# A change to a kernel

A Trainium2 kernel in Tile for eight cores. Each change is traced through the code before it is run; then its result is given, and at the end why.

## The inputs

From the reference program:

~~~python
D_MODEL = 1024
BATCH = 1
SEQ = 128
DEPTH = 1
DEC_BATCH = 1
DEC_SEQ = 256
PAST_LEN = 128
GRID_W = 64
D_CONV = D_MODEL
D_RNN = D_MODEL
N_RNN_HEADS = 8
RNN_HEAD_DIM = D_RNN // N_RNN_HEADS
CONV_MIX_W = 3
CONV_MIX_LEFT = 1
RNN_CONV_W = 4
RNN_CONV_LEFT = 2
RG_C = 8.0
N_GROUPS = 4
EXPERTS_PER_GROUP = 8
N_EXPERTS = N_GROUPS * EXPERTS_PER_GROUP
TOP_K = 2
D_EXPERT = 512
EPS = 1e-6
D_IN = 3 * D_CONV + 2 * D_RNN + 2 * D_MODEL
IN_SPLITS = (D_CONV, 2 * D_CONV, 3 * D_CONV, 3 * D_CONV + D_RNN, 3 * D_CONV + 2 * D_RNN,
             3 * D_CONV + 2 * D_RNN + D_MODEL)
F32 = jnp.float32
kernel_name = 'hybrid_conv_rglru_hmoe_diffusion_step'
~~~

The reference program's inputs, by name, type and shape, before any split over the cores:

~~~text
x_prompt: bfloat16 [1, 128, 1024]
x_sample: bfloat16 [1, 256, 1024]
state_rnn: bfloat16 [1, 1, 2, 1024]
c: bfloat16 [1, 1024]
c_ctx: bfloat16 [1024]
w_ada: bfloat16 [1, 1024, 6144]
b_ada: bfloat16 [1, 6144]
g_norm1: bfloat16 [1, 1024]
g_norm2: bfloat16 [1, 1024]
w_in: bfloat16 [1, 1024, 7168]
conv_w: bfloat16 [1, 3, 1024]
w_conv_out: bfloat16 [1, 1024, 1024]
rnn_conv_w: bfloat16 [1, 4, 1024]
rnn_conv_b: bfloat16 [1, 1024]
w_gate_a: bfloat16 [1, 2, 8, 128, 128]
b_gate_a: bfloat16 [1, 2, 1024]
w_gate_x: bfloat16 [1, 2, 8, 128, 128]
b_gate_x: bfloat16 [1, 2, 1024]
lam: bfloat16 [1, 2, 1024]
w_rnn_out: bfloat16 [1, 1024, 1024]
w_o: bfloat16 [1, 1024, 1024]
w_router_group: bfloat16 [1, 1024, 4]
b_router_group: bfloat16 [1, 4]
w_router_expert: bfloat16 [1, 1024, 32]
b_router_expert: bfloat16 [1, 32]
w1: bfloat16 [1, 32, 1024, 512]
w3: bfloat16 [1, 32, 1024, 512]
w2: bfloat16 [1, 32, 512, 1024]
g_final: bfloat16 [1024]
~~~

## The kernel

This version passes the check below. Lines that stand in the diff are not repeated here, as marked.

~~~python
import contextlib
import concourse.bass as bass
from concourse import mybir
F32 = mybir.dt.float32
BF = mybir.dt.bfloat16
F16 = mybir.dt.float16
I32 = mybir.dt.int32
ALU = mybir.AluOpType
ACT = mybir.ActivationFunctionType
AX = mybir.AxisListType
G = [list(range(8))]
EIGHT = ("core_a", "core_b", "hbm")
T = 384
CAP = 64
EPS = 1e-6
def input_shard_spec():
    last2 = (None, None, EIGHT)
    return {
        "c": (None, EIGHT),
        "c_ctx": (EIGHT,),
        "w_ada": (None, EIGHT, None),
        "conv_w": last2,
        "rnn_conv_w": last2,
        "rnn_conv_b": (None, EIGHT),
        "w_gate_a": (None, None, EIGHT, None, None),
        "w_gate_x": (None, None, EIGHT, None, None),
        "b_gate_a": last2,
        "b_gate_x": last2,
        "lam": last2,
# ... lines 30 to 35 stand in the diff
    V, S, P, PE, SP = nc.vector, nc.scalar, nc.gpsimd, nc.tensor, nc.sync
    with contextlib.ExitStack() as st:
        sb = st.enter_context(tc.sbuf_pool(name="sb", bufs=1))
        ps = st.enter_context(tc.psum_pool(name="ps", bufs=8))
        def tile(shape, dt, name):
            if name in OFF_E:
                return pe.tile(list(shape), dt, name=name, offset=OFF_E[name])
            if name in OFF_R:
                return pr.tile(list(shape), dt, name=name, offset=OFF_R[name])
# ... lines 45 to 52 stand in the diff
            OFF_E[f"hT{k_}"] = 20480 + 768 * k_
# ... lines 54 to 130 stand in the diff
        P.memset(ident[:], 1.0)
        P.affine_select(out=ident[:], in_=ident[:], compare_op=ALU.is_equal, fill=0.0, base=0,
                        pattern=[[-1, 128]], channel_multiplier=1)
        identb = tile([128, 128], BF, "identb")
        P.tensor_copy(identb[:], ident[:])
        tri = tile([128, 128], BF, "tri")
        P.memset(tri[:], 1.0)
        P.affine_select(out=tri[:], in_=tri[:], compare_op=ALU.is_gt, fill=0.0, base=0,
# ... lines 139 to 146 stand in the diff
        P.memset(one1[:], 1.0 + 2.0 ** -23)
# ... lines 148 to 158 stand in the diff
        V.tensor_mul(sil[:], sg[:], cT[:])
        s4 = tile([128, 4], F16, "s4")
        V.tensor_copy(s4[:, 0:2], sil[:])
        V.tensor_sub(s4[:, 2:4], sil[:], s4[:, 0:2])
        pa = bank("pa")
        for j in range(16):
            PE.matmul(pa[:, 4 * j:4 * j + 4], wada[:, 128 * j:128 * j + 128], s4[:], start=True, stop=True)
        m1s = tile([128, 32], F32, "m1s")
        V.tensor_reduce(m1s[:], pa[:, 0:64].rearrange("p (j h c) -> p j c h", h=2, c=2), AX.X, ALU.add)
        m1r = tile([128, 8, 32], F32, "m1r")
        with tc.collective(replica_groups=G, shared_outs=[m1r[:]], sems=1) as cc:
            n = cc.remote_dma_broadcast_einops(m1r[:], m1s[:], remote_sem=cc.sems[0], repeat="R p f -> S p R f")
# ... lines 171 to 180 stand in the diff
        ex = tile([128, 2], F32, "ex")
        S.activation(ex[:], la[:], ACT.Exp, scale=-1.0)
        up = tile([128, 2], F32, "up")
        V.tensor_scalar_add(up[:], ex[:], 1.0)
        lnu = tile([128, 2], F32, "lnu")
        S.activation(lnu[:], up[:], ACT.Ln)
        dd = tile([128, 2], F32, "dd")
        V.tensor_scalar(dd[:], up[:], -1.0, 1e-30, ALU.add, ALU.max)
        V.reciprocal(dd[:], dd[:])
        V.tensor_mul(lnu[:], lnu[:], ex[:])
        V.tensor_mul(lnu[:], lnu[:], dd[:])
        nsp = tile([128, 2], F32, "nsp")
# ... lines 193 to 209 stand in the diff
            V.tensor_scalar_mul(dhi[:, t, :], ident[:], rstd[:, t:t + 1])
            V.scalar_tensor_tensor(dlo[:, t, :], ident[:], rstd[:, t:t + 1], dhi[:, t, :], ALU.mult, ALU.subtract)
        hT = [tile([128, T], F16, f"hT{k}") for k in range(8)]
        for k in range(8):
            px = bank("px")
            for t in range(3):
                xs = x[:, t, 128 * k:128 * k + 128]
                PE.matmul(px[:, 128 * t:128 * t + 128], xs, dhi[:, t, :], start=True, stop=False)
                PE.matmul(px[:, 128 * t:128 * t + 128], xs, dlo[:, t, :], start=False, stop=True)
            S.activation(hT[k][:, 0:128], px[:, 0:128], ACT.Identity, bias=mod1[:, k, 0:1], scale=A1[:, k, 0:1])
            V.tensor_scalar(hT[k][:, 128:384], px[:, 128:384], A1[:, k, 1:2], mod1[:, k, 1:2], ALU.mult, ALU.add)
        def seg(s):
            p = bank(f"u{s}")
            for k in range(8):
                PE.matmul(p[:, 0:T], win[s][:, k, :], hT[k][:], start=k == 0, stop=k == 7)
            return p
        xp = tile([128, 389], F32, "xp")
        P.memset(xp[:], 0.0)
        pxr = seg(3)
        S.copy(xp[:, 2:130], pxr[:, 0:128])
        S.copy(xp[:, 132:388], pxr[:, 128:384])
        xc = tile([128, 386], F32, "xc")
        V.tensor_scalar(xc[:], xp[:, 0:386], par[:, 3:4], par[:, 7:8], ALU.mult, ALU.add)
# ... lines 233 to 246 stand in the diff
        S.copy(cs[:], pc[:, 0:T])
        cvp = tile([128, 390], F32, "cvp")
        P.memset(cvp[:], 0.0)
        pv = seg(2)
        def rows4(ap):
            return ap.rearrange("p (r c) -> p r c", r=4)
        V.tensor_mul(cvp[:, 1:129], pv[:, 0:128], cs[:, 0:128])
        V.tensor_mul(cvp[:, 130:390].rearrange("p (r c) -> p r c", r=4)[:, :, 0:64], rows4(pv[:, 128:384]),
                     rows4(cs[:, 128:384]))
        cvo = tile([128, 388], F32, "cvo")
        V.tensor_scalar_mul(cvo[:], cvp[:, 0:388], par[:, 0:1])
        for k in range(1, 3):
            V.scalar_tensor_tensor(cvo[:], cvp[:, k:k + 388], par[:, k:k + 1], cvo[:], ALU.mult, ALU.add)
        pbb = seg(0)
        V.tensor_mul(za[:, 0:128], pbb[:, 0:128], cvo[:, 0:128])
        cvo_s = cvo[:, 129:388]
        for q in range(4):
            V.tensor_mul(za[:, 128 + 64 * q:192 + 64 * q], pbb[:, 128 + 64 * q:192 + 64 * q],
                         cvo[:, 129 + 65 * q:193 + 65 * q])
        ZA = tile([128, 8, T], F16, "ZA")
        with tc.collective(replica_groups=G, shared_outs=[ZA[:]], sems=1) as cc:
# ... lines 268 to 298 stand in the diff
            cc.wait_inc(cc.sems[0], n, acquire=[ZB[:]])
        pma = seg(5)
        sa = tile([128, T], F32, "sa")
        S.activation(sa[:], pma[:, 0:T], ACT.Sigmoid)
        pmb = seg(6)
        sbm = tile([128, T], F32, "sbm")
        S.activation(sbm[:], pmb[:, 0:T], ACT.Sigmoid)
        pa2 = bank("pa2")
# ... lines 307 to 313 stand in the diff
        m2r = tile([128, 8, 64], F32, "m2r")
        with tc.collective(replica_groups=G, shared_outs=[m2r[:]], sems=1) as cc:
            n = cc.remote_dma_broadcast_einops(m2r[:], m2s[:], remote_sem=cc.sems[0], repeat="R p f -> S p R f")
# ... lines 317 to 325 stand in the diff
            P.tensor_copy(o[:, :, 0:16], src[:, :, 0:1].to_broadcast([128, 8, 16]))
            P.tensor_copy(o[:, :, 16:48], src[:, :, 1:2].to_broadcast([128, 8, 32]))
            return o
        g1e = expand(mod2[:, 0], "g1e")
        B2e = expand(mod2[:, 1], "B2e")
        A2e = expand(A2[:], "A2e")
# ... lines 332 to 338 stand in the diff
        for R in range(8):
            PE.matmul(pya[:, 0:T], wco[:, R, :], ZA[:, R, :], start=R == 0, stop=R == 7)
        pyb = bank("pyb")
        for R in range(8):
            PE.matmul(pyb[:, 0:T], wro[:, R, :], ZB[:, R, 0:T], start=R == 0, stop=R == 7)
        V.tensor_mul(sa[:], sa[:], pya[:, 0:T])
# ... lines 345 to 359 stand in the diff
        sto = tile([8, 2, 128], BF, "sto")
# ... lines 361 to 371 stand in the diff
            return t[:].rearrange("p k t -> p (k t)")
# ... lines 373 to 384 stand in the diff
        S.activation(rs2[:], lr2[:], ACT.Exp, scale=-0.5)
        h2 = tile([128, 8, 48], F32, "h2")
        V.tensor_mul(f(h2), f(x2), f(A2e))
        V.tensor_mul(h2[:], h2[:], rs2[:].unsqueeze(1).to_broadcast([128, 8, 48]))
        V.tensor_add(f(h2), f(h2), f(B2e))
        h2h = tile([128, 8, 48], F16, "h2h")
        V.tensor_copy(f(h2h), f(h2))
        h2l = tile([128, 8, 48], F16, "h2l")
        V.tensor_sub(f(h2l), f(h2), f(h2h))
        prt = bank("prt")
        wrv = wr[:, :, 4:36].rearrange("p k (g s) -> p k s g", s=8)
        for c0, c1, get in ((0, 4, lambda k: wr[:, k, 0:4]), (4, 36, lambda k: wrv[:, k])):
            for k in range(8):
                PE.matmul(prt[0:48, c0:c1], h2h[:, k, :], get(k), start=k == 0, stop=False)
                PE.matmul(prt[0:48, c0:c1], h2l[:, k, :], get(k), start=False, stop=False)
            bview = br[:, 0:4] if c0 == 0 else br[:, 4:36].rearrange("o (g s) -> o s g", s=8)
            PE.matmul(prt[0:48, c0:c1], onesb[0:1, 0:48], bview, start=False, stop=True)
        h2t = tile([48, 1024], F16, "h2t")
        for hh in range(2):
            pt = bank("pt")
            for k in range(4):
                PE.matmul(pt[0:48, 128 * k:128 * k + 128], h2h[:, 4 * hh + k, :], ident[:], start=True, stop=True)
            S.copy(h2t[:, 512 * hh:512 * hh + 512], pt[0:48, :])
        H2 = tile([128, 3, 1024], F16, "H2")
        with tc.collective(replica_groups=G, shared_outs=[H2[:]], sems=1) as cc:
            n = 0
            for t in range(3):
                n += cc.remote_dma_broadcast_einops(H2[:, t, :], h2t[16 * t:16 * t + 16, :], remote_sem=cc.sems[0],
                                                    repeat="R i f -> S (R i) f")
            cc.wait_inc(cc.sems[0], n, acquire=[H2[:]])
        L = tile([48, 36], F32, "L")
        V.tensor_copy(L[:], prt[0:48, 0:36])
        gmax = tile([48, 2], F32, "gmax")
        V.tensor_reduce(gmax[:, 0:1], L[:, 0:4], AX.X, ALU.max)
        V.tensor_scalar_mul(gmax[:, 1:2], gmax[:, 0:1], -1.0)
        eg = tile([48, 4], F32, "eg")
        se = tile([48, 1], F32, "se")
        S.activation(eg[:], L[:, 0:4], ACT.Exp, bias=gmax[:, 1:2], accum_out=se[:, 0:1])
        pen = tile([48, 4], F32, "pen")
        V.tensor_scalar(pen[:], L[:, 0:4], gmax[:, 0:1], -1.0, ALU.is_equal, ALU.add)
        lem = tile([48, 8, 4], F32, "lem")
        V.scalar_tensor_tensor(lem[:], pen[:].unsqueeze(1).to_broadcast([48, 8, 4]), 1e30,
                               L[:, 4:36].rearrange("p (s g) -> p s g", g=4), ALU.mult, ALU.add)
        lemf = lem[:].rearrange("p s g -> p (s g)")
        top = tile([48, 8], F32, "top")
        V.max(top[:], lemf)
        dl = tile([48, 1], F32, "dl")
        V.tensor_sub(dl[:], top[:, 1:2], top[:, 0:1])
        e2 = tile([48, 1], F32, "e2")
        S.activation(e2[:], dl[:], ACT.Exp)
        den = tile([48, 1], F32, "den")
        V.scalar_tensor_tensor(den[:], e2[:], 1.0, se[:], ALU.add, ALU.mult)
        gw = tile([48, 2], F32, "gw")
        V.reciprocal(gw[:, 0:1], den[:])
        V.tensor_mul(gw[:, 1:2], gw[:, 0:1], e2[:])
        gt = tile([48, 32], F32, "gt")
        gt2 = tile([48, 32], F32, "gt2")
        V.tensor_scalar(gt[:], lemf, top[:, 0:1], gw[:, 0:1], ALU.is_equal, ALU.mult)
        V.tensor_scalar(gt2[:], lemf, top[:, 1:2], gw[:, 1:2], ALU.is_equal, ALU.mult)
        V.tensor_add(gt[:], gt[:], gt2[:])
        GT = tile([128, 3, 4], F32, "GT")
        with tc.collective(replica_groups=G, shared_outs=[GT[:]], sems=1) as cc:
            n = 0
            for t in range(3):
                n += cc.remote_dma_broadcast_einops(GT[:, t, :], gt[16 * t:16 * t + 16, :], remote_sem=cc.sems[0],
                                                    rearrange="R i (S g) -> S (R i) g")
            cc.wait_inc(cc.sems[0], n, acquire=[GT[:]])
        mk = tile([128, 3, 4], BF, "mk")
        V.tensor_scalar(mk[:], GT[:], 0.0, None, ALU.is_gt)
        cum = tile([128, 2, 4], BF, "cum")
        V.tensor_copy(cum[:, 0], mk[:, 0])
        V.tensor_add(cum[:, 1], mk[:, 0], mk[:, 1])
        ppos = bank("ppos")
        mkf = mk[:].rearrange("p t e -> p (t e)")
        PE.matmul(ppos[:, 0:12], tri[:], mkf, start=True, stop=False)
        PE.matmul(ppos[:, 4:12], onesb[:], cum[:].rearrange("p t e -> p (t e)"), start=False, stop=True)
        v = tile([128, 3, 4], F32, "v")
        vf = v[:].rearrange("p t e -> p (t e)")
        V.scalar_tensor_tensor(vf, ppos[:, 0:12], 1.0, mkf, ALU.add, ALU.mult)
        pcnt = bank("pcnt")
        ctot = tile([128, 4], BF, "ctot")
        V.tensor_add(ctot[:], cum[:, 1], mk[:, 2])
        PE.matmul(pcnt[0:1, 0:4], onesb[:, 0:1], ctot[:], start=True, stop=True)
        cmax = tile([1, 1], F32, "cmax")
        V.tensor_reduce(cmax[:], pcnt[0:1, 0:4], AX.X, ALU.max)
        ci = tile([1, 1], I32, "ci")
        V.tensor_copy(ci[:], cmax[:])
# ... lines 472 to 480 stand in the diff
            hg = tile([128, 8, 4, CAP], F16, "hg")
            for k in range(8):
                pgt = bank("pgt")
                for t in range(3):
                    PE.matmul(pgt[:, 0:256], H2[:, t, 128 * k:128 * k + 128], oh[:, t].rearrange("p e s -> p (e s)"),
                              start=t == 0, stop=t == 2)
                if k % 2:
                    S.copy(hg[:, k].rearrange("p e s -> p (e s)"), pgt[:, 0:256])
                else:
                    V.tensor_copy(hg[:, k].rearrange("p e s -> p (e s)"), pgt[:, 0:256])
            og = tile([128, 2, T], F16, "og")
            Y = tile([128, 2, 1024], F16, "Y")
            for q in range(2):
                pog = bank("pog")
                for t in range(3):
                    PE.matmul(pog[:, 128 * t:128 * t + 128], ohg[:, t, 2 * q:2 * q + 2].rearrange("p e s -> p (e s)"),
                              ident[:], start=True, stop=True)
                V.tensor_copy(og[:, q, :], pog[:, 0:T])
                zt = tile([128, 2, 4, CAP], BF, f"zt{q}")
                for eo in range(2):
                    e = 2 * q + eo
                    ph = bank("ph")
                    for wi, ww in ((0, w1[e]), (1, w3[e])):
                        for ff in range(4):
                            for k in range(8):
                                PE.matmul(ph[:, 256 * wi + 64 * ff:256 * wi + 64 * ff + 64],
                                          ww[:, k, 128 * ff:128 * ff + 128], hg[:, k, e, :],
                                          start=k == 0, stop=k == 7)
                    sl = tile([128, 256], F32, f"sl{eo}")
                    S.activation(sl[:], ph[:, 0:256], ACT.Silu)
                    V.tensor_mul(zt[:, eo].rearrange("p f s -> p (f s)"), sl[:], ph[:, 256:512])
                for n_ in range(2):
                    py = bank("py")
                    for ff in range(4):
                        for eo in range(2):
                            e = 2 * q + eo
                            PE.matmul(py[64 * eo:64 * eo + 64, :], zt[:, eo, ff, :],
                                      w2[e][:, ff, 512 * n_:512 * n_ + 512], start=ff == 0, stop=ff == 3)
                    if n_:
                        S.copy(Y[:, q, 512:1024], py[:])
                    else:
                        V.tensor_copy(Y[:, q, 0:512], py[:])
# ... lines 523 to 529 stand in the diff
                        S.copy(YS[:, :, k], src)
                    else:
# ... lines 532 to 543 stand in the diff
                                               remote_sem=cc.sems[0], rearrange="R p S f -> S p R f")
            cc.wait_inc(cc.sems[0], n, acquire=[YR[:]])
        pyr = bank("pyr")
        for R in range(8):
            PE.matmul(pyr[:, 0:T], ident[:], YR[:, R, :], start=R == 0, stop=R == 7)
        x3 = tile([128, 8, 48], F32, "x3")
        V.tensor_mul(f(x3), pyr[:, 0:384], f(g2e))
        V.tensor_add(f(x3), f(x3), f(x2))
# ... lines 552 to 575 stand in the diff
            for t in range(3):
                n += cc.remote_dma_broadcast_einops(O[:, t, :], ot[16 * t:16 * t + 16, :], remote_sem=cc.sems[0],
                                                    repeat="R i f -> S (R i) f")
            cc.wait_inc(cc.sems[0], n, acquire=[O[:]])
        SP.dma_start(out=outs[0][0], in_=O[:, 0, :])
        SP.dma_start(out=outs[1][0].rearrange("(t p) d -> p t d", p=128), in_=O[:, 1:3, :])
~~~

## The check

Each version is built for the chip and then run in the instruction-level simulator with its race detector on. The run must end, and the outputs must be finite and agree with the reference within bounds. A version can fail by a data race, a semaphore race, a deadlock, NaN or inf, wrong values, a read of memory that it has not written, or a refusal by the build. The simulator fills memory that was never written with NaN and refuses most reads of bytes that still belong to an earlier tile. Tile gives a tile its slot at its first write; tiles of one tag take their slots in the order in which the code first writes them, while other ready work may be reordered; a deadlock over slots is found when the kernel is built.

## Change 1, to the kernel above

~~~diff
--- before.py
+++ after.py
@@ -30,6 +30,7 @@
         "state_rnn": (None, None, None, EIGHT),
         "w_conv_out": last2,
         "w_rnn_out": last2,
+        "w_o": (None, EIGHT, None),
     }
 def kernel(tc, ins, outs):
     nc = tc.nc
@@ -45,8 +46,8 @@
             return sb.tile(list(shape), dt, name=name)
         pe = st.enter_context(tc.sbuf_pool(name="pe", bufs=1))
         pr = st.enter_context(tc.sbuf_pool(name="pr", bufs=1))
-        OFF_E = {"x": 14336, "wo": 26624, "wadaB": 43008, "ZA": 51200, "H2": 51200,
-                 "w1_2": 43008, "w3_2": 26624, "w2_2": 34816, "w1_3": 0, "w3_3": 8192, "w2_3": 16384}
+        OFF_E = {"x": 14336, "wadaB": 26624, "ZA": 34816, "H2": 34816,
+                 "w1_2": 26624, "w1_3": 0, "w3_3": 8192, "w2_3": 16384}
         for i_, s_ in enumerate((3, 1, 2, 0, 4, 5, 6)):
             OFF_E[f"win{s_}"] = 2048 * i_
         for k_ in range(8):
@@ -54,77 +55,83 @@
         OFF_R = {"r": 0, "ig": 3104, "a": 6208, "w": 9312, "u": 12416, "xp": 15520, "xc": 17088, "hf": 18656,
                  "hb": 20224, "gel": 21792, "cs": 23328, "cvp": 24864, "cvo": 26432, "junk0": 28000, "junk1": 32096,
                  "hg": 0, "oh": 4096, "ohg": 5632, "og": 7168, "Y": 8704, "zt0": 12800, "zt1": 13824,
-                 "sl0": 14848, "sl1": 15872, "YS": 16896, "YR": 23040, "O": 29184}
+                 "sl0": 14848, "sl1": 15872, "XS": 16896, "XR": 23040, "YS": 16896, "YR": 23040, "O": 29184}
+        last = []
+        def dep(later, earlier, cls=mybir.DependencyClass.NoSync):
+            tc.add_manual_dep(later.ins, earlier.ins.name,
+                              mybir.DependencyInfo(cls, mybir.DependencyReason.DATA), reason="order")
+        DEPTH = 4
+        def load(out, in_):
+            d = SP.dma_start(out=out, in_=in_)
+            if last:
+                dep(d, last[-1])
+            if len(last) >= DEPTH:
+                dep(d, last[-DEPTH], mybir.DependencyClass.Sync)
+            last.append(d)
+            return d
         def bank(name):
             return ps.tile([128, 512], F32, name=name, tag="bank")
         pid = SP.partition_id()
-        wada = tile([128, 2048], BF, "wada")
-        wadaB = tile([128, 4096], BF, "wadaB")
-        SP.dma_start(out=wada[:, 0:2048], in_=ins["w_ada"][0, :, 0:2048])
         cT = tile([128, 2], BF, "cT")
         S.dma_start(out=cT[:, 0:1], in_=ins["c_ctx"][:].unsqueeze(1))
         S.dma_start(out=cT[:, 1:2], in_=ins["c"][0, :].unsqueeze(1))
+        S.preload_act_table_set("sigmoid_and_others")
+        wada = tile([128, 2048], BF, "wada")
+        load(wada[:], ins["w_ada"][0, :, 0:2048])
         x = tile([128, 3, 1024], BF, "x")
-        SP.dma_start(out=x[:, 0, :], in_=ins["x_prompt"][0])
-        SP.dma_start(out=x[:, 1:3, :], in_=ins["x_sample"][0].rearrange("(t p) d -> p t d", p=128))
-        rows = tile([64, 128], BF, "rows")
-        V.memset(rows[:], 0.0)
-        S.dma_start(out=rows[0:3, :], in_=ins["conv_w"][0])
-        S.dma_start(out=rows[3:7, :], in_=ins["rnn_conv_w"][0])
-        S.dma_start(out=rows[7:8, :], in_=ins["rnn_conv_b"][:, :])
-        S.dma_start(out=rows[8:10, :], in_=ins["b_gate_a"][0])
-        S.dma_start(out=rows[10:12, :], in_=ins["b_gate_x"][0])
-        S.dma_start(out=rows[12:14, :], in_=ins["lam"][0])
-        S.dma_start(out=rows[14:16, :], in_=ins["state_rnn"][0, 0])
-        S.dma_start(out=rows[16:24, :], in_=ins["g_norm1"][0, :].rearrange("(r j) -> r j", j=128))
-        S.dma_start(out=rows[24:40, :], in_=ins["b_ada"][0, 0:2048].rearrange("(r j) -> r j", j=128))
-        par8 = tile([128, 6, 8], BF, "par8")
-        S.dma_start(out=par8[:, 0:4, :], in_=ins["b_ada"][0, 2048:6144].rearrange("(s p k) -> p s k", p=128, k=8))
-        S.dma_start(out=par8[:, 4, :], in_=ins["g_norm2"][0, :].rearrange("(p k) -> p k", k=8))
-        S.dma_start(out=par8[:, 5, :], in_=ins["g_final"].rearrange("(p k) -> p k", k=8))
-        win = []
-        order = {3: 0, 1: 1, 2: 2, 0: 3, 4: 4, 5: 5, 6: 6}
-        for s in order:
+        load(x[:, 0, :], ins["x_prompt"][0])
+        load(x[:, 1, :], ins["x_sample"][0, 0:128])
+        load(x[:, 2, :], ins["x_sample"][0, 128:256])
+        rowsA = tile([72, 128], BF, "rowsA")
+        P.dma_start(out=rowsA[0:48, :], in_=ins["b_ada"][0, :].rearrange("(r j) -> r j", j=128))
+        P.dma_start(out=rowsA[48:56, :], in_=ins["g_norm1"][0, :].rearrange("(r j) -> r j", j=128))
+        P.dma_start(out=rowsA[56:64, :], in_=ins["g_norm2"][0, :].rearrange("(r j) -> r j", j=128))
+        P.dma_start(out=rowsA[64:72, :], in_=ins["g_final"].rearrange("(r j) -> r j", j=128))
+        rows = tile([16, 128], BF, "rows")
+        P.dma_start(out=rows[12:14, :], in_=ins["lam"][0])
+        P.dma_start(out=rows[0:3, :], in_=ins["conv_w"][0])
+        P.dma_start(out=rows[3:7, :], in_=ins["rnn_conv_w"][0])
+        P.dma_start(out=rows[7:8, :], in_=ins["rnn_conv_b"][:, :])
+        P.dma_start(out=rows[8:10, :], in_=ins["b_gate_a"][0])
+        P.dma_start(out=rows[10:12, :], in_=ins["b_gate_x"][0])
+        P.dma_start(out=rows[14:16, :], in_=ins["state_rnn"][0, 0])
+        win = {}
+        for s in (3, 1, 2, 0, 4, 5, 6):
             w = tile([128, 8, 128], BF, f"win{s}")
-            SP.dma_start(
-                out=w[:],
-                in_=ins["w_in"][0, :, bass.ds(pid * 128 + s * 1024, 128)].rearrange("(k p) j -> p k j", p=128),
-            )
-            win.append((s, w))
+            load(w[:], ins["w_in"][0, :, bass.ds(pid * 128 + s * 1024, 128)].rearrange("(k p) j -> p k j", p=128))
+            win[s] = w
             if s == 3:
                 wga = tile([128, 2, 128], BF, "wga")
                 wgx = tile([128, 2, 128], BF, "wgx")
-                SP.dma_start(out=wga[:], in_=ins["w_gate_a"][0, :, 0].rearrange("d i j -> i d j"))
-                SP.dma_start(out=wgx[:], in_=ins["w_gate_x"][0, :, 0].rearrange("d i j -> i d j"))
-        win = dict(win)
+                load(wga[:], ins["w_gate_a"][0, :, 0].rearrange("d i j -> i d j"))
+                load(wgx[:], ins["w_gate_x"][0, :, 0].rearrange("d i j -> i d j"))
         wco = tile([128, 8, 128], BF, "wco")
-        SP.dma_start(out=wco[:], in_=ins["w_conv_out"][0].rearrange("(k p) j -> p k j", p=128))
+        load(wco[:], ins["w_conv_out"][0].rearrange("(k p) j -> p k j", p=128))
         wro = tile([128, 8, 128], BF, "wro")
-        SP.dma_start(out=wro[:], in_=ins["w_rnn_out"][0].rearrange("(k p) j -> p k j", p=128))
-        SP.dma_start(out=wadaB[:], in_=ins["w_ada"][0, :, 2048:6144])
+        load(wro[:], ins["w_rnn_out"][0].rearrange("(k p) j -> p k j", p=128))
+        wadaB = tile([128, 4096], BF, "wadaB")
+        load(wadaB[:, 0:2048], ins["w_ada"][0, :, 2048:4096])
+        load(wadaB[:, 2048:4096], ins["w_ada"][0, :, 4096:6144])
+        wo = tile([128, 1024], BF, "wo")
+        load(wo[:], ins["w_o"][0])
         xo = tile([48, 1024], BF, "xo")
-        SP.dma_start(out=xo[0:16, :], in_=ins["x_prompt"][0, bass.ds(pid * 16, 16), :])
-        SP.dma_start(out=xo[16:32, :], in_=ins["x_sample"][0, bass.ds(pid * 16, 16), :])
-        SP.dma_start(out=xo[32:48, :], in_=ins["x_sample"][0, bass.ds(pid * 16 + 128, 16), :])
-        wo = tile([128, 8, 1024], BF, "wo")
-        SP.dma_start(out=wo[:], in_=ins["w_o"][0].rearrange("(k p) j -> p k j", p=128))
+        load(xo[0:16, :], ins["x_prompt"][0, bass.ds(pid * 16, 16), :])
+        load(xo[16:32, :], ins["x_sample"][0, bass.ds(pid * 16, 16), :])
+        load(xo[32:48, :], ins["x_sample"][0, bass.ds(pid * 16 + 128, 16), :])
         wr = tile([128, 8, 36], BF, "wr")
-        SP.dma_start(out=wr[:, :, 0:4], in_=ins["w_router_group"][0].rearrange("(p k) g -> p k g", k=8))
-        SP.dma_start(out=wr[:, :, 4:36], in_=ins["w_router_expert"][0].rearrange("(p k) g -> p k g", k=8))
+        load(wr[:, :, 0:4], ins["w_router_group"][0].rearrange("(k p) g -> p k g", p=128))
+        load(wr[:, :, 4:36], ins["w_router_expert"][0].rearrange("(k p) g -> p k g", p=128))
         br = tile([1, 36], BF, "br")
-        SP.dma_start(out=br[:, 0:4], in_=ins["b_router_group"][:, :])
-        SP.dma_start(out=br[:, 4:36], in_=ins["b_router_expert"][:, :])
+        load(br[:, 0:4], ins["b_router_group"][:, :])
+        load(br[:, 4:36], ins["b_router_expert"][:, :])
         w1, w3, w2 = [], [], []
         def load_expert(e):
-            a = tile([128, 8, 512], BF, f"w1_{e}")
-            SP.dma_start(out=a[:], in_=ins["w1"][0, bass.ds(pid + 8 * e, 1)].rearrange("o (p k) j -> p (o k) j", k=8))
-            b = tile([128, 8, 512], BF, f"w3_{e}")
-            SP.dma_start(out=b[:], in_=ins["w3"][0, bass.ds(pid + 8 * e, 1)].rearrange("o (p k) j -> p (o k) j", k=8))
-            c = tile([128, 4, 1024], BF, f"w2_{e}")
-            SP.dma_start(out=c[:], in_=ins["w2"][0, bass.ds(pid + 8 * e, 1)].rearrange("o (k p) j -> p (o k) j", p=128))
-            w1.append(a)
-            w3.append(b)
-            w2.append(c)
+            for nm, lst, kk in (("w1", w1, 8), ("w3", w3, 8), ("w2", w2, 4)):
+                a = tile([128, kk, 4096 // kk], BF, f"{nm}_{e}")
+                src = ins[nm][0, bass.ds(pid + 8 * e, 1)].rearrange("o (k p) j -> p (o k) j", p=128)
+                for hh in range(2):
+                    load(a[:, hh * kk // 2:(hh + 1) * kk // 2], src[:, hh * kk // 2:(hh + 1) * kk // 2])
+                lst.append(a)
         load_expert(0)
         load_expert(1)
         ident = tile([128, 128], F16, "ident")
@@ -139,8 +146,6 @@
                         pattern=[[1, 128]], channel_multiplier=-1)
         onesb = tile([128, 128], BF, "onesb")
         P.memset(onesb[:], 1.0)
-        onesf = tile([128, 128], F32, "onesf")
-        P.memset(onesf[:], 1.0)
         epsc = tile([128, 1], F32, "epsc")
         P.memset(epsc[:], EPS)
         one1 = tile([128, 1], F32, "one1")
@@ -148,11 +153,13 @@
         iota = tile([128, CAP], F32, "iota")
         P.iota(iota[:], pattern=[[1, CAP]], base=1, channel_multiplier=0, allow_small_or_imprecise_dtypes=True)
         pb = bank("pb")
-        PE.matmul(pb[:, 0:64], rows[:], identb[0:64, 0:64], start=True, stop=True)
-        par = tile([128, 64], F32, "par")
-        V.tensor_copy(par[:], pb[:, 0:64])
-        par8f = tile([128, 6, 8], F32, "par8f")
-        P.tensor_copy(par8f[:], par8[:])
+        PE.matmul(pb[:, 0:72], rowsA[:], identb[0:72, 0:72], start=True, stop=True)
+        pA = tile([128, 72], F32, "pA")
+        V.tensor_copy(pA[:], pb[:, 0:72])
+        pb2 = bank("pb2")
+        PE.matmul(pb2[:, 0:16], rows[:], identb[0:16, 0:16], start=True, stop=True)
+        par = tile([128, 16], F32, "par")
+        V.tensor_copy(par[:], pb2[:, 0:16])
         sg = tile([128, 2], F32, "sg")
         S.activation(sg[:], cT[:], ACT.Sigmoid)
         sil = tile([128, 2], F32, "sil")
@@ -171,10 +178,22 @@
             cc.wait_inc(cc.sems[0], n, acquire=[m1r[:]])
         mod1 = tile([128, 16, 2], F32, "mod1")
         V.tensor_reduce(mod1[:].rearrange("p j c -> p (j c)"), m1r[:].rearrange("p r f -> p f r"), AX.X, ALU.add)
-        V.tensor_add(mod1[:], mod1[:], par[:, 24:40].unsqueeze(2).to_broadcast([128, 16, 2]))
+        V.tensor_add(mod1[:], mod1[:], pA[:, 0:16].unsqueeze(2).to_broadcast([128, 16, 2]))
         A1 = tile([128, 8, 2], F32, "A1")
-        V.scalar_tensor_tensor(A1[:], mod1[:, 8:16, :], 1.0, par[:, 16:24].unsqueeze(2).to_broadcast([128, 8, 2]),
+        V.scalar_tensor_tensor(A1[:], mod1[:, 8:16, :], 1.0, pA[:, 48:56].unsqueeze(2).to_broadcast([128, 8, 2]),
                                ALU.add, ALU.mult)
+        ss = tile([128, 3], F32, "ss")
+        for t in range(3):
+            junk = tile([128, 1024], F32, f"junk{t % 2}")
+            if t == 1:
+                V.scalar_tensor_tensor(junk[:], x[:, t, :], 1.0, x[:, t, :], ALU.mult, ALU.mult, accum_out=ss[:, t:t + 1])
+            else:
+                S.activation(junk[:], x[:, t, :], ACT.Square, accum_out=ss[:, t:t + 1])
+        S.preload_act_table_set("natural_log_exp_and_others")
+        lr = tile([128, 3], F32, "lr")
+        S.activation(lr[:], ss[:], ACT.Ln, bias=epsc[:, 0:1], scale=1.0 / 1024)
+        rstd = tile([128, 3], F32, "rstd")
+        S.activation(rstd[:], lr[:], ACT.Exp, scale=-0.5)
         lam = par[:, 12:14]
         la = tile([128, 2], F32, "la")
         S.activation(la[:], lam, ACT.Abs)
@@ -193,17 +212,6 @@
         V.tensor_scalar(nsp[:], lam, -1.0, 0.0, ALU.mult, ALU.max)
         V.tensor_add(nsp[:], nsp[:], lnu[:])
         V.tensor_scalar_mul(nsp[:], nsp[:], -8.0)
-        ss = tile([128, 3], F32, "ss")
-        for t in range(3):
-            junk = tile([128, 1024], F32, f"junk{t % 2}")
-            if t == 1:
-                V.scalar_tensor_tensor(junk[:], x[:, t, :], 1.0, x[:, t, :], ALU.mult, ALU.mult, accum_out=ss[:, t:t + 1])
-            else:
-                S.activation(junk[:], x[:, t, :], ACT.Square, accum_out=ss[:, t:t + 1])
-        lr = tile([128, 3], F32, "lr")
-        S.activation(lr[:], ss[:], ACT.Ln, bias=epsc[:, 0:1], scale=1.0 / 1024)
-        rstd = tile([128, 3], F32, "rstd")
-        S.activation(rstd[:], lr[:], ACT.Exp, scale=-0.5)
         dhi = tile([128, 3, 128], BF, "dhi")
         dlo = tile([128, 3, 128], BF, "dlo")
         for t in range(3):
@@ -233,14 +241,27 @@
         for k in range(1, 4):
             V.scalar_tensor_tensor(xc[:], xp[:, k:k + 386], par[:, 3 + k:4 + k], xc[:], ALU.mult, ALU.add)
         xc16 = tile([128, 386], F16, "xc16")
+        S.preload_act_table_set("sigmoid_and_others")
         S.copy(xc16[:], xc[:])
         r = tile([128, 2, 386], F32, "r")
         ig = tile([128, 2, 386], F32, "ig")
+        u = tile([128, 2, 386], F32, "u")
         for d in range(2):
-            for w, b0, dst in ((wga, 8, r), (wgx, 10, ig)):
+            for w, b0, dst in ((wgx, 10, ig), (wga, 8, r)):
                 pg = bank("pg")
                 PE.matmul(pg[:, 0:386], w[:, d, :], xc16[:], start=True, stop=True)
                 S.activation(dst[:, d, :], pg[:, 0:386], ACT.Sigmoid, bias=par[:, b0 + d:b0 + d + 1])
+            P.tensor_tensor(u[:, d, :], ig[:, d, :], xc[:], ALU.mult)
+        S.preload_act_table_set("natural_log_exp_and_others")
+        a = tile([128, 2, 386], F32, "a")
+        w = tile([128, 2, 386], F32, "w")
+        for d in range(2):
+            S.activation(a[:, d, :], r[:, d, :], ACT.Exp, scale=nsp[:, d:d + 1])
+            V.tensor_mul(w[:, d, :], a[:, d, :], a[:, d, :])
+        for d in range(2):
+            S.activation(w[:, d, :], w[:, d, :], ACT.Ln, bias=one1[:, 0:1], scale=-1.0)
+            S.activation(w[:, d, :], w[:, d, :], ACT.Exp, scale=0.5)
+        S.preload_act_table_set("gelu_apprx_tanh_and_others")
         za = tile([128, T], F16, "za")
         pc = seg(1)
         cs = tile([128, T], F32, "cs")
@@ -268,31 +289,26 @@
             n = cc.remote_dma_broadcast_einops(ZA[:], za[:], remote_sem=cc.sems[0], repeat="R p f -> S p R f")
             cc.wait_inc(cc.sems[0], n, acquire=[ZA[:]])
         pgr = seg(4)
-        a = tile([128, 2, 386], F32, "a")
-        for d in range(2):
-            S.activation(a[:, d, :], r[:, d, :], ACT.Exp, scale=nsp[:, d:d + 1])
-        V.memset(a[:, :, 128:130], 0.0)
-        w = tile([128, 2, 386], F32, "w")
-        V.tensor_mul(w[:], a[:], a[:])
-        S.activation(w[:], w[:], ACT.Ln, bias=one1[:, 0:1], scale=-1.0)
-        S.activation(w[:], w[:], ACT.Exp, scale=0.5)
-        u = tile([128, 2, 386], F32, "u")
-        V.tensor_mul(u[:], ig[:], xc[:].unsqueeze(1).to_broadcast([128, 2, 386]))
-        V.tensor_mul(u[:], u[:], w[:])
-        V.memset(u[:, :, 128:130], 0.0)
-        V.tensor_copy(u[:, 0, 129:130], par[:, 14:15])
+        gel = tile([128, T], F32, "gel")
+        S.activation(gel[:], pgr[:, 0:T], ACT.Gelu_apprx_tanh)
+        S.preload_act_table_set("sigmoid_and_others")
         hf = tile([128, 386], F32, "hf")
         hb = tile([128, 386], F32, "hb")
-        V.tensor_tensor_scan(hf[:], a[:, 0, :], u[:, 0, :], 0.0, ALU.mult, ALU.add)
-        V.tensor_tensor_scan(hb[:, ::-1], a[:, 1, ::-1], u[:, 1, ::-1], par[:, 15:16], ALU.mult, ALU.add)
-        gel = tile([128, T], F32, "gel")
-        S.activation(gel[:], pgr[:, 0:T], ACT.Gelu_apprx_tanh)
+        for d in range(2):
+            V.tensor_mul(u[:, d, :], u[:, d, :], w[:, d, :])
+            if d == 0:
+                V.tensor_tensor_scan(hf[:, 0:128], a[:, 0, 0:128], u[:, 0, 0:128], 0.0, ALU.mult, ALU.add)
+                V.tensor_tensor_scan(hf[:, 130:386], a[:, 0, 130:386], u[:, 0, 130:386], par[:, 14:15], ALU.mult, ALU.add)
+            else:
+                V.tensor_tensor_scan(hb[:, 127::-1], a[:, 1, 127::-1], u[:, 1, 127::-1], 0.0, ALU.mult, ALU.add)
+                V.tensor_tensor_scan(hb[:, 385:129:-1], a[:, 1, 385:129:-1], u[:, 1, 385:129:-1], par[:, 15:16],
+                                     ALU.mult, ALU.add)
         zb = tile([128, 386], F16, "zb")
         V.tensor_copy(zb[:, 384:385], hf[:, 127:128])
         V.tensor_copy(zb[:, 385:386], hb[:, 0:1])
-        V.tensor_add(hf[:], hf[:], hb[:])
-        V.tensor_mul(zb[:, 0:128], hf[:, 0:128], gel[:, 0:128])
-        V.tensor_mul(zb[:, 128:384], hf[:, 130:386], gel[:, 128:384])
+        for c0, c1, c2 in ((0, 0, 128), (128, 130, 256)):
+            V.tensor_add(hf[:, c1:c1 + c2], hf[:, c1:c1 + c2], hb[:, c1:c1 + c2])
+            V.tensor_mul(zb[:, c0:c0 + c2], hf[:, c1:c1 + c2], gel[:, c0:c0 + c2])
         ZB = tile([128, 8, 386], F16, "ZB")
         with tc.collective(replica_groups=G, shared_outs=[ZB[:]], sems=1) as cc:
             n = cc.remote_dma_broadcast_einops(ZB[:], zb[:], remote_sem=cc.sems[0], repeat="R p f -> S p R f")
@@ -307,7 +323,7 @@
         for sgm in range(4):
             for k in range(8):
                 j = sgm * 8 + k
-                PE.matmul(pa2[:, 4 * j:4 * j + 4], wadaB[:, bass.ds(1024 * sgm + k, 128, 8)], s4[:],
+                PE.matmul(pa2[:, 4 * j:4 * j + 4], wadaB[:, 128 * j:128 * j + 128], s4[:],
                           start=True, stop=True)
         m2s = tile([128, 64], F32, "m2s")
         V.tensor_reduce(m2s[:], pa2[:, 0:128].rearrange("p (j h c) -> p j c h", h=2, c=2), AX.X, ALU.add)
@@ -317,9 +333,9 @@
             cc.wait_inc(cc.sems[0], n, acquire=[m2r[:]])
         mod2 = tile([128, 4, 8, 2], F32, "mod2")
         V.tensor_reduce(mod2[:].rearrange("p s k c -> p (s k c)"), m2r[:].rearrange("p r f -> p f r"), AX.X, ALU.add)
-        V.tensor_add(mod2[:], mod2[:], par8f[:, 0:4, :].unsqueeze(3).to_broadcast([128, 4, 8, 2]))
+        V.tensor_add(mod2[:], mod2[:], pA[:, 16:48].rearrange("p (s k) -> p s k", k=8).unsqueeze(3).to_broadcast([128, 4, 8, 2]))
         A2 = tile([128, 8, 2], F32, "A2")
-        V.scalar_tensor_tensor(A2[:], mod2[:, 2], 1.0, par8f[:, 4, :].unsqueeze(2).to_broadcast([128, 8, 2]),
+        V.scalar_tensor_tensor(A2[:], mod2[:, 2], 1.0, pA[:, 56:64].unsqueeze(2).to_broadcast([128, 8, 2]),
                                ALU.add, ALU.mult)
         def expand(src, name):
             o = tile([128, 8, 48], F32, name)
@@ -332,7 +348,7 @@
         g2e = expand(mod2[:, 3], "g2e")
         pxo = bank("pxo")
         for k in range(8):
-            PE.matmul(pxo[:, 48 * k:48 * k + 48], xo[:, bass.ds(k, 128, 8)], identb[0:48, 0:48], start=True, stop=True)
+            PE.matmul(pxo[:, 48 * k:48 * k + 48], xo[:, 128 * k:128 * k + 128], identb[0:48, 0:48], start=True, stop=True)
         xT = tile([128, 8, 48], F32, "xT")
         S.copy(xT[:].rearrange("p k t -> p (k t)"), pxo[:, 0:384])
         pya = bank("pya")
@@ -345,15 +361,27 @@
         V.tensor_mul(sbm[:], sbm[:], pyb[:, 0:T])
         mg = tile([128, 3, 8, 16], F32, "mg")
         V.tensor_add(mg[:].rearrange("p t s i -> p (t s i)"), sa[:], sbm[:])
-        mx = tile([128, 8, 2, 3, 16], F16, "mx")
+        mx = tile([128, 2, 8, 3, 16], F16, "mx")
         mgp = mg[:].rearrange("p t s i -> p s t i")
-        V.tensor_copy(mx[:, :, 0], mgp)
-        V.tensor_sub(mx[:, :, 1], mgp, mx[:, :, 0])
-        MX = tile([128, 8, 96], F16, "MX")
-        with tc.collective(replica_groups=G, shared_outs=[MX[:]], sems=1) as cc:
-            n = cc.remote_dma_broadcast_einops(MX[:], mx[:].rearrange("p s h t i -> p s (h t i)"),
+        V.tensor_copy(mx[:, 0], mgp)
+        V.tensor_sub(mx[:, 1], mgp, mx[:, 0])
+        XS = tile([128, 8, 8, 48], F16, "XS")
+        for k in range(8):
+            pm = bank("pm")
+            for h in range(2):
+                PE.matmul(pm[:, 0:T], wo[:, 128 * k:128 * k + 128], mx[:, h].rearrange("p s t i -> p (s t i)"),
+                          start=h == 0, stop=h == 1)
+            src = pm[:, 0:T].rearrange("p (s t) -> p s t", s=8)
+            if k % 2:
+                S.copy(XS[:, :, k], src)
+            else:
+                V.tensor_copy(XS[:, :, k], src)
+        XR = tile([128, 8, T], F16, "XR")
+        with tc.collective(replica_groups=G, shared_outs=[XR[:]], sems=1) as cc:
+            n = cc.remote_dma_broadcast_einops(XR[:], XS[:].rearrange("p s k t -> p s (k t)"),
                                                remote_sem=cc.sems[0], rearrange="R p S f -> S p R f")
-            cc.wait_inc(cc.sems[0], n, acquire=[MX[:]])
+            cc.wait_inc(cc.sems[0], n, acquire=[XR[:]])
+        S.preload_act_table_set("natural_log_exp_and_others")
         pst = bank("pst")
         for d in range(2):
             PE.matmul(pst[0:8, 128 * d:128 * d + 128], ZB[:, :, 384 + d], ident[:], start=True, stop=True)
@@ -361,11 +389,8 @@
         S.copy(sto[:].rearrange("r d j -> r (d j)"), pst[0:8, 0:256])
         SP.dma_start(out=outs[2][0, 0].rearrange("d (r j) -> r d j", j=128), in_=sto[:])
         pm = bank("pm")
-        for k in range(8):
-            for R in range(8):
-                for h in range(2):
-                    PE.matmul(pm[:, 48 * k:48 * k + 48], wo[:, R, bass.ds(k, 128, 8)], MX[:, R, 48 * h:48 * h + 48],
-                              start=(R == 0 and h == 0), stop=(R == 7 and h == 1))
+        for R in range(8):
+            PE.matmul(pm[:, 0:T], ident[:], XR[:, R, :], start=R == 0, stop=R == 7)
         load_expert(2)
         load_expert(3)
         def f(t):
@@ -373,12 +398,11 @@
         x2 = tile([128, 8, 48], F32, "x2")
         V.tensor_mul(f(x2), pm[:, 0:384], f(g1e))
         V.tensor_add(f(x2), f(x2), f(xT))
-        sq = tile([128, 8, 48], F32, "sq")
+        sq = tile([128, 8, 48], BF, "sq")
         S.activation(f(sq), f(x2), ACT.Square)
-        sqr = tile([128, 48], F32, "sqr")
-        V.tensor_reduce(sqr[:], sq[:].rearrange("p k t -> p t k"), AX.X, ALU.add)
         pss = bank("pss")
-        PE.matmul(pss[:, 0:48], onesf[:], sqr[:], start=True, stop=True)
+        for k in range(8):
+            PE.matmul(pss[:, 0:48], onesb[:], sq[:, k, :], start=k == 0, stop=k == 7)
         lr2 = tile([128, 48], F32, "lr2")
         S.activation(lr2[:], pss[:, 0:48], ACT.Ln, bias=epsc[:, 0:1], scale=1.0 / 1024)
         rs2 = tile([128, 48], F32, "rs2")
@@ -472,9 +496,10 @@
         YS = tile([128, 8, 8, 3, 16], F16, "YS")
         def moe_pass(first):
             oh = tile([128, 3, 4, CAP], F16, "oh")
-            V.tensor_tensor(oh[:].rearrange("p t e s -> p (t e) s"),
-                            iota[:].unsqueeze(1).to_broadcast([128, 12, CAP]),
-                            vf.unsqueeze(2).to_broadcast([128, 12, CAP]), ALU.is_equal)
+            for eng, c0, c1 in ((V, 0, 8), (P, 8, 12)):
+                eng.tensor_tensor(oh[:].rearrange("p t e s -> p (t e) s")[:, c0:c1],
+                                  iota[:].unsqueeze(1).to_broadcast([128, c1 - c0, CAP]),
+                                  vf[:, c0:c1].unsqueeze(2).to_broadcast([128, c1 - c0, CAP]), ALU.is_equal)
             ohg = tile([128, 3, 4, CAP], F16, "ohg")
             P.tensor_tensor(ohg[:].rearrange("p t e s -> p (t e) s"), oh[:].rearrange("p t e s -> p (t e) s"),
                             GT[:].rearrange("p t e -> p (t e)").unsqueeze(2).to_broadcast([128, 12, CAP]), ALU.mult)
@@ -523,7 +548,7 @@
             for k in range(8):
                 pc_ = bank("pc_")
                 for q in range(2):
-                    PE.matmul(pc_[:, 0:T], Y[:, q, bass.ds(k, 128, 8)], og[:, q, :], start=q == 0, stop=q == 1)
+                    PE.matmul(pc_[:, 0:T], Y[:, q, 128 * k:128 * k + 128], og[:, q, :], start=q == 0, stop=q == 1)
                 src = pc_[:, 0:T].rearrange("p (t s i) -> p s t i", t=3, s=8)
                 if first:
                     if k % 2:
@@ -532,12 +557,14 @@
                         V.tensor_copy(YS[:, :, k], src)
                 else:
                     V.tensor_add(YS[:, :, k], YS[:, :, k], src)
+        S.preload_act_table_set("silu_and_others")
         moe_pass(True)
         cnt = nc.values_load(ci[0:1, 0:1], min_val=0, max_val=384)
         with tc.If(cnt > CAP):
             with tc.For_i(0, (cnt - 1) // CAP, 1):
                 V.tensor_scalar_add(vf, vf, -float(CAP))
                 moe_pass(False)
+        S.preload_act_table_set("natural_log_exp_and_others")
         YR = tile([128, 8, T], F16, "YR")
         with tc.collective(replica_groups=G, shared_outs=[YR[:]], sems=1) as cc:
             n = cc.remote_dma_broadcast_einops(YR[:], YS[:].rearrange("p s k t i -> p s (k t i)"),
@@ -552,24 +579,22 @@
         S.activation(f(sq), f(x3), ACT.Square)
         pn = bank("pn")
         for k in range(8):
-            PE.matmul(pn[0:48, 0:1], sq[:, k, :], onesf[:, 0:1], start=k == 0, stop=k == 7)
+            PE.matmul(pn[0:48, 0:1], sq[:, k, :], onesb[:, 0:1], start=k == 0, stop=k == 7)
         lr3 = tile([48, 1], F32, "lr3")
         S.activation(lr3[:], pn[0:48, 0:1], ACT.Ln, bias=epsc[0:48, 0:1], scale=1.0 / 1024)
         rs3 = tile([48, 1], F32, "rs3")
         S.activation(rs3[:], lr3[:], ACT.Exp, scale=-0.5)
         o16 = tile([128, 8, 48], F16, "o16")
-        V.tensor_mul(o16[:], x3[:], par8f[:, 5, :].unsqueeze(2).to_broadcast([128, 8, 48]))
+        V.tensor_mul(o16[:], x3[:], pA[:, 64:72].unsqueeze(2).to_broadcast([128, 8, 48]))
         ot = tile([48, 1024], BF, "ot")
-        otv = ot[:].rearrange("t (p k) -> t k p", k=8)
         for hh in range(2):
             po = bank("po")
             for k in range(4):
                 PE.matmul(po[0:48, 128 * k:128 * k + 128], o16[:, 4 * hh + k, :], ident[:], start=True, stop=True)
-            src = po[0:48, :].rearrange("t (k p) -> t k p", k=4)
             if hh:
-                S.activation(otv[:, 4:8, :], src, ACT.Copy, scale=rs3[:, 0:1])
+                S.activation(ot[:, 512:1024], po[0:48, :], ACT.Copy, scale=rs3[:, 0:1])
             else:
-                V.tensor_scalar_mul(otv[:, 0:4, :], src, rs3[:, 0:1])
+                V.tensor_scalar_mul(ot[:, 0:512], po[0:48, :], rs3[:, 0:1])
         O = tile([128, 3, 1024], BF, "O")
         with tc.collective(replica_groups=G, shared_outs=[O[:]], sems=1) as cc:
             n = 0
~~~

### Trace

1. Hunks, in order.
 - Spec: `w_o` becomes sharded on its row axis.
 - Offsets: `wadaB`, `ZA`, `H2`, `w1_2` move; `wo`, `w3_2`, `w2_2` leave `OFF_E`; `XS`, `XR` join `OFF_R`.
 - `dep`/`load`: manual edges, chain of depth 4. Loads are split; parameter rows go to `rowsA` [72,128] and `rows` [16,128] on the Pool queue. Feature layout changes from `(p k)` to `(k p)`.
 - `onesf`, `par8`, `par8f` are removed; `pb2`, `pA` are added.
 - The `ss`/`rstd` block moves up; table preloads are added.
 - Gates: `u`, `a`, `w` are computed early and per direction; both scans are split in two.
 - Mixer: the exchange of `MX` becomes partial products `XS` exchanged into `XR`.
 - `sq` becomes BF; `oh` is split over Vector and Pool; the last slices are contiguous.

2. Offsets. `x` is 14336..20480, `hT0..7` 20480..26624, `wadaB` 26624 + 8192 = 34816, `ZA`/`H2` 34816 + 6144 = 40960. `w1_2` covers exactly `wadaB`; `w1_3`, `w3_3`, `w2_3` span 0..24576 over `win`, `x`, `hT`. All those expert loads are traced in `load_expert(2)` and `load_expert(3)`, after the last `seg(6)` and the `pa2` matmuls. No live pair overlaps. In the pools, `sb` gains `wo` 2048, `w3_2` and `w2_2` 16384, `rowsA` 256 and `pA` 288, about 18976. It loses `onesf` 512, `MX` 1536, `sq` 768, `par8` 96, `par8f` 192, `sqr` 192, `par` 192, about 3488. `pe` falls from 57344 to 40960. Net is about -900 bytes, so the total shrinks.

3. Can the chain in `load` deadlock? Trip 1 has an empty `last`, so no edge; trip 2 has a NoSync edge to trip 1; trip 5 adds a Sync edge to `last[-4]`, trip 1. `d` is appended after its edges, so each goes to an earlier load. The argument order `(later.ins, earlier.ins.name)` agrees with an edge running from the later instruction to the one it follows, as `issue_after` does. Loads up to `load_expert(1)` take fresh space. The first that waits on compute is `w1_2`, needing the `pa2` matmuls; these read `wadaB` and `s4`, loaded earlier in the chain. No cycle forms.

4. Rows. `rows` gets 0:3, 3:7, 7:8, 8:10, 10:12, 12:14, 14:16: all 16, so the missing memset leaves no hole. `rowsA` gets 48 + 8 + 8 + 8 = 72. The matmul contracts 72 partitions against `identb[0:72, 0:72]`, giving `pA[p, r]` = row r, element p. Readers: `pA[:, 0:16]` and `48:56` for the first modulation, `16:48` as (s k), `56:64` for g_norm2, `64:72` for g_final. Indices match the writers. Every printed use of `par8f`, `onesf` and `par[:, 16:40]` is replaced.

5. Layout. Feature is now 128k+p. `wadaB` block j = 8*sgm+k starts at 1024*sgm+128k, matching `pA[:, 16:48]`. `xo`, both `wr` views and `w1`/`w3` use the same order. `h2t` column 512hh+128k+p is now the natural feature, so `H2[:, t, 128k:...]` feeds `hg[:, k]` in the order of `w1`. `w2` has natural columns, and `Y[:, q, 128k:...]` follows. `ot` is written in natural order. Expert halves for kk=8 are 0:4 and 4:8, for kk=4 0:2 and 2:4, covering everything.

6. Scans: does anything read the now unwritten `hf[:, 128:130]` or `hb[:, 128:130]`? Forward writes 0:128 and 130:386. Backward `127::-1` gives 127..0 (128 elements) and `385:129:-1` gives 385..130 (256). Readers are `hf[:, 127:128]`, `hb[:, 0:1]`, then c1=0 for 128 and c1=130 for 256. The gap is never read. Initial values: formerly `u[:,0,129]=par14` with a zero `a` made h[129]=par14; now the initial is `par[:, 14:15]`. Backward, the prompt restarts at 0.0 in place of the zeroed gap. Same recurrences.

7. Gates. At columns 128:130 `a` is no longer zeroed, but `xc` covers all 386 columns, so `r`, `ig`, `a` are finite there. `Ln` sees 1+2^-23-a², positive for a up to 1. `P.tensor_tensor(u[:, d, :], ig[:, d, :], xc[:], ...)` has only SBUF operands, which the Trainium skill's rule on Pool and PSUM permits. The names `u`, `a`, `w` are bound before use, and their `OFF_R` ranges (6208, 9312, 12416, each 3088) are disjoint.

8. Mixer exchange. `w_o` per core is [1,128,1024]; its rows are this core's channels, the partitions of `mg`. For k=0, a middle k=4 and k=7, `pm` = `wo[:, 128k:+128]`ᵀ times hi plus lo of `mx`, columns (s t i), 384 wide in one bank. The copy puts them in `XS[:, s, k, 48]`. Slice S goes to core S at `XR[:, R, (k t)]`, and eight identity matmuls sum R. Result `pm[:, 48k+16t+i]` matches `xT` and `g1e`. Start flags are one group per bank at a time.

9. Space for `XS` (16896..23040) and `XR` (23040..29184): these cover `xc`, `hf`, `hb`, `gel`, `cs`, `cvp`, `cvo` and part of `junk0`. Could a fast peer write `XR` while this core still reads `cvo` or `gel`? `shared_outs=[XR[:]]` makes it the collective's output, whose ready signals peers wait for, and Tile's releases depend on all accessors of the older tiles. `YS`/`YR` later reuse those bytes, behind the `XS` send and `XR` matmuls. `O` begins at 29184, the end of `XR`.

10. Banks: eight `pm` tiles, then `pst`, then `pm`. Each is evacuated by a copy into `XS` or a following reader, and none needs a later bank to be freed. `pb2` likewise drains to `par`.

11. `oh`: Vector writes rows 0:8, Pool 8:12, disjoint; `vf` and `iota` are in SBUF, and `ohg` and `pgt` read after both through Tile's tracking. `sq` in BF meets `onesb` in BF for `pss` and `pn`; accumulation stays fp32 in PSUM.

12. Precision: `XS` rounds partials to fp16, about 2^-11, and `sq` rounds to 2^-8 averaged over 1024 terms. `hT`, `za`, `zb` already carry fp16 rounding, so the routing margin is not newly of another order, although a close top-2 choice could flip.

13. Preloads touch only the activation table; the Trainium skill states that the compiler back end places a load before every activation that needs one, so a reordered preload does not change values. Its builder call has no printed definition.

14. Forecast: the riskiest new access is the remote write into `XR` over old scratch, closed by `shared_outs=[XR[:]]` with `cc.wait_inc(cc.sems[0], n, acquire=[XR[:]])`. Residual risks are rounding at the router and a builder refusal of the new calls. No fault follows from the printed lines, so a pass is expected.

Verdict before the run: it passes the check (chance of passing: 80 in 100).

### Result

The version was refused by the build.

~~~text
AssertionError: tensor_tensor on nc.gpsimd: is_equal with in0 dt.float32, in1 dt.float32 and out dt.float16 has no Pool-engine datapath: with a floating-point out the Pool engine runs only pow, or add, subtract and mult on floating-point inputs (neuron-cc: NCC_IBIR766 "the Pool engine only supports pow/add/subtract/mult for float TensorTensor", or NCC_IXCG966 / NCC_IXCG083 when in0 is a 32- or 64-bit integer); use nc.vector.tensor_tensor
~~~

## Trying a fix

The message says that a Pool tensor_tensor cannot run is_equal from two float32 inputs into float16; with a floating-point output Pool runs only pow, or add, subtract and mult on floating-point inputs. In moe_pass the second trip of "for eng, c0, c1 in ((V, 0, 8), (P, 8, 12)):" binds eng to P, with iota and vf, both F32, as inputs and oh, F16, as output. That tuple set the fault off; the kernel before it compared all 12 rows on V. Step 11 checked rows and memory, not the operation. A repair has to keep the comparison on Vector, since no float subtract or mult alone yields an exact 0 or 1 for equality. The other printed Pool tensor_tensor calls, for u and ohg, are mult on floats and stay.

~~~diff
--- before.py
+++ after.py
@@ -497,5 +497,5 @@
         def moe_pass(first):
             oh = tile([128, 3, 4, CAP], F16, "oh")
-            for eng, c0, c1 in ((V, 0, 8), (P, 8, 12)):
+            for eng, c0, c1 in ((V, 0, 12),):
                 eng.tensor_tensor(oh[:].rearrange("p t e s -> p (t e) s")[:, c0:c1],
                                   iota[:].unsqueeze(1).to_broadcast([128, c1 - c0, CAP]),
~~~

One trip now gives Vector all 12 rows, the same operands and operation that built before the change, so this refusal is gone. No tile, byte or bank is added. The remaining risk is a second fault that the refusal hid: a slot deadlock around the load chain or the expert loads, a race over XR or YS, or rounding at the router. The trace's accounts of these hold on the printed lines, so a pass is more likely than not. Chance of passing: 74 in 100.

The patched version passed the check.

The run confirms that the refusal is gone and that no second fault hid behind it for the check; the patched version was not run on a chip. The patch cures the fault for the check and gives up only the Vector and Pool split of `oh`. "has to keep the comparison on Vector" is stronger than the message, which limits a floating-point output only; a comparison on Pool with an integer output was not tried. The other hunks passed together, none tested alone.

## Why change 1 failed

The deciding rule is the builder's and comes from the message: what Pool may run in a `tensor_tensor` depends on the operation together with the dtypes, and a float output leaves no comparison among the permitted operations. Before the change, the single `V.tensor_tensor` in `moe_pass` kept this comparison off Pool.

On a chip. The build refuses this version, so no program exists and nothing reaches a chip.

The trace in hindsight. Step 11 checked rows, memory space and tracking, and took for granted that Pool can run this operation with these dtypes. Step 14's "No fault follows from the printed lines" rests on that and is false, since the refused call is printed. Step 7 made the same narrow test of `u`, citing only the PSUM rule; that multiply happens to be allowed.

The printed code gave a hint. The Pool `tensor_tensor` calls shown otherwise, `ohg` and `u`, are both `ALU.mult`, while the printed comparisons `pen`, `gt`, `gt2` and `mk` run on Vector, though as `tensor_scalar`, so the hint is weak. `P.affine_select` with `compare_op=ALU.is_equal` is a different instruction and proves nothing for `tensor_tensor`.

Two details of the trace are wrong without touching the result. Step 3 calls `s4` loaded earlier in the chain, but `s4` is computed from `cT`, which comes by `S.dma_start` outside `load`; there is still no cycle. Step 9's list leaves out `xp`, whose bytes 15520..17076 end inside `XS`, which starts at 16896; the same tracking covers it.

To carry over. When a change puts a `tensor_tensor` on Pool, check the ALU operation together with input and output dtypes, as well as memory space: per the message, with a floating-point output Pool runs only pow, or add, subtract and mult on floating-point inputs.
